# Transformer block: differential attention, gated delta rule, gated mixing, feed-forward

A Trainium2 kernel in raw Bass, and a series of changes to it. Each change is traced through the code, then its result is given.

The kernel streams weight chunks from HBM through four slots: the sync queue loads them, `whi` and `wlo` halves are made, and PE multiplies them into rotating PSUM banks. A turn h runs the delta-rule work of head h (seven levels, then a four-step scan) while it prepares head a = h + 1: attention scores, softmax, short convolutions and decay. PE interleaves the projection products with this work through `f.step`, in the shares given by the STEPS tuples. ACT does exponentials, logarithms and copies out of PSUM, and DVE does the elementwise work. Counting semaphores, with values computed from the head, level and scan index, order every hand-over between engines.

## The inputs

The reference program's inputs, by name, type and shape:

~~~text
x: float32 [1, 512, 1024]
p: float32 [1, 1, 512, 256]
w_in: float32 [1, 1024, 9232]
attn_norm: float32 [1, 1024]
qnorm_a: float32 [1, 64]
knorm_a: float32 [1, 64]
lam_a: float32 [1, 4, 64]
subln_a: float32 [1, 128]
rel_bias: float32 [32, 8]
conv_b: float32 [1, 4, 3072]
a_log_b: float32 [1, 8]
dt_bias_b: float32 [1, 8]
onorm_b: float32 [1, 128]
w_br_a: float32 [1, 1024, 1024]
w_br_b: float32 [1, 1024, 1024]
w_out: float32 [1, 1024, 1024]
ffn_norm: float32 [1, 1024]
w_up: float32 [1, 1024, 5632]
conv_ff: float32 [1, 3, 5632]
conv_ff_bias: float32 [1, 5632]
w_down: float32 [1, 2816, 1024]
ple_norm: float32 [1, 1024]
w_ple_gate: float32 [1, 1024, 1024]
w_ple_proj: float32 [1, 256, 1024]
~~~

## The kernel

This version passes the check below. Parts that the changes do not touch are left out, as marked.

~~~python
import math
from contextlib import ExitStack
import numpy as np
import concourse.bass as bass
from concourse import mybir
F32 = mybir.dt.float32
F32R = mybir.dt.float32r
ALU = mybir.AluOpType
ACT = mybir.ActivationFunctionType
AX_X = mybir.AxisListType.X
P = 128
T = 512
NT = T // P
D = 1024
KD = D // P
H = 8
HEAD = 64
LEVELS = (1, 2, 4, 8, 16, 32, 64)
NL = len(LEVELS)
STEPS = ((3, 2, 1, 1, 2), (2,) * 6, (1, 1, 1, 1, 1, 1), (3, (1, 1), (1, 1), (1, 1), (1, 1)), (4, 8))
STEPS_LEAD = ((8, 1, 1, 1, 2), (1,) * 6, (1, 1, 1, 1, 1, 1), (2, (1, 1), (1, 1), (1, 1), (1, 1)), (4, 6))
STEPS_LATE = ((4, 2, 1, 1, 2), (2,) * 6, (0, 0, 0, 0, 0, 0), (2, (1, 0), (1, 0), (1, 0), (1, 0)), (0, 0))
STEPS_LAST = ((4, 4, 4, 2, 2), (3,) * 6, (3, 3, 3, 3, 3, 3), (3, (1, 1), (1, 1), (1, 1), (1, 1)), (0, 0))
FF = 2816
KF = FF // P
PLE = 256
KP = PLE // P
PIECE = 2
EPS = 1e-6
NEG = -1e30
LAM_INIT = 0.8 - 0.6 * math.exp(0.0)
COLS = {"qa": 0, "ka": D, "va": 2 * D, "qb": 3 * D, "kb": 4 * D, "vb": 5 * D, "zb": 6 * D,
        "ba": 7 * D, "g0": 7 * D + 16, "g1": 8 * D + 16}
C_ID, C_FLIP, C_CUM, C_HALF, C_ONES, C_MASK, C_LEVEL, C_HOT = 0, 1, 2, 3, 4, 5, 6, 13
CONST_COLS = C_HOT * P + 384
LINE = 384
PA_ATTN, PA_FFN, PA_PLE, PA_CONV, PA_QN, PA_KN, PA_SUB, PA_ON = 0, 8, 16, 24, 120, 121, 122, 123
PA_TAP = (128, 128 + 44, 256)
PA_FBIAS = 256 + 44
# ... lines 40 to 42 left out
    def put(n, a):
        c[:, n * P:(n + 1) * P] = a
# ... lines 45 to 77 left out
    def at(self, n, turn=0):
        turn, n = turn + n // len(self.slots), n % len(self.slots)
        s, b = self.slots[n], self.banks[n]
        return Chunk(turn * len(self.slots) + (self.first + n), s,
                     turn * self.slots.count(s) + (self.slot0.get(s, 0) + self.slots[:n].count(s) + 1),
                     b, turn * self.banks.count(b) + (self.bank0.get(b, 0) + self.banks[:n].count(b)))
TURN = ("qb", "kb", "vb", "zb", "qa", "ka", "va")
LEAD = ("qb", "kb", "vb", "qa", "ka", "va")
LATE = ("qb", "kb", "vb", "zb")
LAST = ("zb",)
HEAD_BANKS = (1, 0, 2)
AHEAD = {"qa": 2, "ka": 2, "va": 2, "qb": 1, "kb": 1, "vb": 1, "zb": 0}
# ... lines 90 to 93 left out
        def heads(n):
            k = self.count - 4
            return Segment(self, 1, [(self.count + i) % 4 for i in range(n)], [HEAD_BANKS[(k + i) % 3] for i in range(n)])
# ... lines 97 to 113 left out
FFN_PARTS = (8, 8, 6)
FFN_FIRST = (0, 8, 16)
FFN_ORDER = (("up", 0), ("up", 1), ("down", 0), ("up", 2), ("down", 1), ("down", 2))
FFN_HALF = (0, 1, 0)
def build(nc, x, p, w_in, attn_norm, qnorm_a, knorm_a, lam_a, subln_a, rel_bias, conv_b, a_log_b,
# ... lines 119 to 122 left out
    with ctx:
        def sb(name, shape, dt=F32, stack=ctx):
            return stack.enter_context(nc.sbuf_tensor(name, shape, dt))
        sems = {}
        def sem(name):
            if name not in sems:
                sems[name] = ctx.enter_context(nc.semaphore(name))
            return sems[name]
# ... lines 131 to 138 left out
        def const(n):
            return sq[:, n * P:(n + 1) * P]
# ... lines 141 to 209 left out
        bank = [ctx.enter_context(nc.psum_tensor(f"bank{b}", [P, T], F32)) for b in range(8)]
        def tiles(b):
            return bank[b][:, :].rearrange("p (t c) -> p t c", c=P)
        def lane(a, n, odd):
            return a.rearrange("p (b two m) -> p b two m", two=2, m=LEVELS[n])[:, :, odd, :]
        def packed(b, n, odd, t=None):
            at = odd * (T // 2)
            a = bank[b][:, at:at + T // 2] if t is None else bank[b][:, at + t * 64:at + t * 64 + 64]
            return a.rearrange("p (b m) -> p b m", m=LEVELS[n])
        dram_line = nc.dram_tensor("bias_line", (H, LINE), F32, kind="Internal").ap()
# ... lines 220 to 225 left out
        def gt(n):
            return gates[:, n, :, :]
        def gcols(n, h):
            return gates[:, n, :, bass.ds(h, 1)]
        def dyn(t, i):
            return t[:, bass.ds(i, 1), :].rearrange("p a t -> p (a t)")
        def col(n, i=None):
            return pt[:, n:n + 1] if i is None else pt[:, bass.ds(i + n, 1)]
# ... lines 234 to 237 left out
        IN_BANKS = (3, 4, 5, 1, 2)
        @block.sync
        def _(sp):
            def load(c, w, col0, k=KD, row0=0):
                if not isinstance(c.number, int):
                    split = sp.to_reg(c.number - 3)
                    sp.wait_ge(sem("consts_in"), 16)
                    sp.wait_ge(low_ready, split)
                elif c.number > 3:
                    sp.wait_ge(low_ready, c.number - 3)
                src = w[row0:row0 + k * P, bass.ds(col0, P)].rearrange("(k p) n -> p k n", p=P)
                sp.dma_start(raw[c.slot][:, 0:k, :], src).then_inc(arrived[c.slot], 16)
# ... lines 250 to 265 left out
                sp.dma_start(prow[row:row + src.shape[0], plane, :], src).then_inc(sem("params_in"), 16)
            for half_ in range(2):
                for row, src in ((PA_QN, qnorm_a), (PA_KN, knorm_a)):
                    sp.dma_start(prow[row:row + 1, 0, half_ * 64:half_ * 64 + 64], src).then_inc(sem("params_in"), 16)
            sp.dma_start(hot[:, :], consts[0:33, C_HOT * P:]).then_inc(sem("small_in"), 16)
            sp.dma_start(tab[0:32, :], rel_bias).then_inc(sem("small_in"), 16)
            sp.dma_start(lamr[:, :, :], lam_a[0].partition_broadcast(P)).then_inc(sem("small_in"), 16)
            sp.dma_start(alog[:, :], a_log_b[0].partition_broadcast(P)).then_inc(sem("small_in"), 16)
            sp.dma_start(dtb[:, :], dt_bias_b[0].partition_broadcast(P)).then_inc(sem("small_in"), 16)
            load(stream.ba.at(0), w_in0, COLS["ba"])
            for n, name in enumerate(("qa", "ka", "va")):
                load(stream.first.at(n), w_in0, COLS[name])
            for n, name in enumerate(LEAD[:3]):
                load(stream.lead.at(n), w_in0, COLS[name] + (AHEAD[name] - 1) * P)
            sp.wait_ge(sem("line_ready"), 1)
            sp.dma_start(dram_line, line[:, :]).then_inc(sem("line_out"), 16)
            sp.wait_ge(sem("line_out"), 16)
            skew = bass.AP(tensor=dram_line.tensor, offset=0, ap=[[1, P], [LINE, H], [1, 256]])
            sp.dma_start(slope[:, :, :], skew).then_inc(sem("slope_in"), 16)
            for n, name in enumerate(LEAD[3:]):
                load(stream.lead.at(3 + n), w_in0, COLS[name] + (AHEAD[name] - 1) * P)
            for h in range(H - 2):
                for n, name in enumerate(TURN):
                    load(stream.heads[h].at(n), w_in0, h * P + (COLS[name] + AHEAD[name] * P))
            for n, name in enumerate(LATE):
                load(stream.late.at(n), w_in0, COLS[name] + (H - 2 + AHEAD[name]) * P)
            load(stream.last.at(0), w_in0, COLS["zb"] + (H - 1) * P)
            for seg, gate, branch in ((stream.mix_a, COLS["g0"], bra0), (stream.mix_b, COLS["g1"], brb0)):
                with sp.Fori(0, KD // 2) as n:
                    for q in range(2):
# ... lines 296 to 304 left out
            for name, part in FFN_ORDER:
                if name == "up":
# ... lines 307 to 310 left out
                    if part == 0:
                        sp.wait_ge(product_ready, stream.up[0].first)
                        sp.dma_start(p_tok[:, :, :], p[0, 0].rearrange("(t q) c -> q t c", q=P)).then_inc(sem("p_in"), 16)
                else:
# ... lines 315 to 331 left out
        def _(pool):
            def split(c, k=KD):
                pool.wait_ge(high_ready, c.number + 1)
                for k0 in range(0, k, PIECE):
                    ks = slice(k0, min(k0 + PIECE, k))
                    ins = pool.tensor_tensor(wlo[c.slot][:, ks, :], raw[c.slot][:, ks, :],
                                             whi[c.slot][:, ks, :].bitcast(F32), ALU.subtract)
                ins.then_inc(low_ready, 1)
            def both(c):
                if isinstance(c.number, int):
                    come, multiplied = c.arrival * 16, c.number - 3
                else:
                    come, multiplied = pool.to_reg(c.arrival * 16), pool.to_reg(c.number - 3)
                    pool.wait_ge(sem("consts_in"), 16)
                pool.wait_ge(arrived[c.slot], come)
                pool.wait_ge(product_ready, multiplied)
                pool.tensor_copy(whi[c.slot][:, :, :], raw[c.slot][:, :, :]).then_inc(high_ready, 1)
                split(c)
            for c in [stream.ba.at(0)] + [stream.first.at(n) for n in range(3)] + [stream.lead.at(n) for n in range(3)]:
                split(c)
            for n in range(3, 6):
                both(stream.lead.at(n))
            for h in range(H - 2):
                for n in range(7):
                    both(stream.heads[h].at(n))
            for n in range(4):
                both(stream.late.at(n))
            both(stream.last.at(0))
            for n in range(8 + 3):
                both(stream.mix_a.at(n))
            split(stream.mix_a.at(8 + 3))
# ... lines 363 to 376 left out
        def _(pe):
            for name in ("a_turned", "a_scores"):
                pe.sem_inc(sem(name), 1)
            def gemm(c, x_hi, x_lo, k=KD, x0=0, more=None, ready=None):
# ... lines 381 to 393 left out
                if more is not None:
                    mm = more(acc)
                mm.then_inc(product_ready, 1)
                yield
            def run(*gens):
# ... lines 399 to 402 left out
                def __init__(self, *gens):
                    self.gens = list(gens)
                def step(self, n=1):
                    for _ in range(n):
                        while self.gens:
                            try:
                                next(self.gens[0])
                                break
                            except StopIteration:
                                self.gens.pop(0)
# ... lines 413 to 421 left out
            pe.transpose(bank[7][:, 2 * P:2 * P + 88], prow[0:88, 2, :], ident[0:88, 0:88]).then_inc(sem("params_T"), 1)
            pe.matmul(bank[6][0:H, 0:LINE], tab[:, :], hot[:, :], start=True, stop=True).then_inc(sem("line_mm"), 1)
            for c in range(KD):
                if c == 0:
# ... lines 426 to 440 left out
            for n in range(H // 2):
                if n >= 2:
                    pe.wait_ge(sem("bias_ready"), n - 1)
                pe.matmul(bank[6 + n % 2][:, :], flip, slope[:, 2 * n:2 * n + 2, :].rearrange("p a b -> p (a b)"),
                          start=True, stop=True).then_inc(sem("bias_mm"), 1)
            run(gemm(stream.first.at(2), hn_hi, hn_lo))
            pe.wait_ge(sem("g_ready"), 1)
            gg = gates[:, G_G, :, :].rearrange("p t h -> p (t h)")
            pe.matmul(bank[5][:, 64:96], cum, gg, start=True, stop=True)
            pe.matmul(bank[5][:, 96:128], ones, gg, start=True, stop=True).then_inc(sem("g_sums"), 1)
            def qk_sum(h, n, c):
                pe.wait_ge(sem("a_sq"), h * 2 + (n + 1))
                pe.matmul(bank[c.bank][:, :], half, sqr[n][:, :], start=True, stop=True).then_inc(sem("a_sum"), 1)
            def v_turn(h):
                pe.wait_ge(sem("va_raw"), h + 1)
# ... lines 456 to 477 left out
            def attend(h):
                pe.wait_ge(sem("a_wT"), h * 4 + 4)
                pe.wait_ge(sem("va_ready"), h + 1)
                for t in range(NT):
                    mm = pe.matmul(bank[3][:, t * P:T], va[:, t * P:(t + 1) * P], wT[:, t, t * P:T],
                                   start=(t == 0), stop=(t == NT - 1), skip_group_check=True)
                mm.then_inc(sem("a_out"), 1)
            def b_sum(h, n):
# ... lines 486 to 488 left out
                else:
                    pe.wait_ge(sem("b_ln"), h * 2 + 1)
                pe.matmul(bank[6][:, :], ones, sqb[n][:, :], start=True, stop=True).then_inc(sem("b_sum"), 1)
            def rows(h, plane, done):
                for t in range(NT):
                    mm = pe.transpose(tiles(6)[:, t, :], gates[:, plane, t, h:h + 1].to_broadcast([P, P]), ident)
                mm.then_inc(sem(done), 1)
            def ob_sum(h):
                pe.wait_ge(sem("ob_sq"), h + 1)
                pe.matmul(bank[5][:, :], ones, sqo[:, :], start=True, stop=True).then_inc(sem("ob_sum"), 1)
            def turn(h, at, fill, delta=True, attention=True, more_a=True, steps=STEPS):
                a = h + 1
# ... lines 501 to 511 left out
                if delta:
                    if h > 0:
                        pe.wait_ge(sem("ob_scaled"), h)
                        pe.wait_ge(sem("ob_sq"), h)
                    for t in range(NT):
                        s = slice(t * P, (t + 1) * P)
# ... lines 518 to 522 left out
                if delta:
                    pe.wait_ge(sem("ct"), h * NL + 1)
                    for t in range(NT):
                        mm = pe.transpose(tiles(7)[:, t, :], ct[0][:, t, :], ident)
# ... lines 527 to 539 left out
                for n in range(1, NL):
                    if delta:
                        pe.wait_ge(sem("ct"), h * NL + (n + 1))
                        pe.wait_ge(sem("xi"), h * (NL - 1) + n)
                        for t in range(NT):
                            mm = pe.matmul(tiles(7)[:, t, :], ct[n % 2][:, t, :], xi[:, t, :], start=True, stop=True)
                        mm.then_inc(sem("level_u"), 1)
                    f.step(first[n - 1])
                    if delta:
                        pe.wait_ge(sem("ui"), h * (NL - 1) + n)
                        pe.wait_ge(sem("xt"), h * NL + n)
                        if n == 1 and h > 0:
                            pe.wait_ge(sem("ob_sum_read"), h)
                        if n < NL - 1:
                            for t in range(NT):
                                pe.matmul(packed(5, n, 0, t), xt[:, t, :], lane(ui[:, t, :], n, 0), start=True, stop=True)
                        for t in range(NT):
                            mm = pe.matmul(packed(5, n, 1, t), ui[:, t, :], lane(xt[:, t, :], n, 1), start=True, stop=True)
                        mm.then_inc(sem("level_vt"), 1)
                    f.step(second[n - 1])
                    if n == 1 and delta:
                        pe.wait_ge(sem("vb_ready"), h + 1)
                        pe.wait_ge(sem("kb_read"), h + 1)
                        for t in range(NT):
                            mm = pe.transpose(tiles(6)[:, t, :], vb[:, t * P:(t + 1) * P], ident)
# ... lines 565 to 573 left out
                    if n == 4 and attention:
                        pe.wait_ge(sem("g_rows_read"), a + 1)
                        pe.wait_ge(sem("eg"), a + 1)
                        rows(a, G_BETA, "b_rows")
                    if n in (5, 6) and attention:
                        b_sum(a, n - 5)
                if delta:
                    pe.wait_ge(sem("xt"), h * NL + NL)
                    for t in range(NT):
                        mm = pe.matmul(tiles(5)[:, t, :], kbe[:, t, :], xt[:, t, :], start=True, stop=True)
                    mm.then_inc(sem("w_mm"), 1)
                    pe.wait_ge(sem("turned_read"), h + 1)
                    for t in range(NT):
                        mm = pe.matmul(tiles(7)[:, t, :], xt[:, t, :], vbt[:, t, :], start=(t == 0), stop=True,
                                       skip_group_check=True)
                    mm.then_inc(sem("u_mm"), 1)
                f.step(scan[0])
                if attention:
                    turn_w(a, 3)
                    v_turn(a)
                for t in range(NT):
                    ts = slice(t * P, (t + 1) * P)
                    if delta and t > 0:
                        pe.wait_ge(sem("state"), h * 3 + t)
                        pe.matmul(tiles(7)[:, t, :], wt_[:, t, :], state[:, :], start=False, stop=True,
                                  skip_group_check=True).then_inc(sem("ws"), 1)
                        pe.matmul(bank[6][:, ts], state[:, :], qeg[:, t, :], start=True, stop=False, skip_group_check=True)
                    f.step(scan[1 + t][0])
                    if delta:
                        pe.wait_ge(sem("vnew"), h * NT + (t + 1))
                        if t == 0:
                            pe.wait_ge(sem("w_copied"), h + 1)
                            if attention:
                                pe.wait_ge(sem("b_ln"), a * 2 + 2)
                        if t < NT - 1:
                            pe.matmul(bank[5][:, 0:P], kdec[:, t, :], us[:, t, :], start=True, stop=True).then_inc(sem("kv"), 1)
                        mm = pe.matmul(bank[6][:, ts], us[:, t, :], at_[:, t, :], start=(t == 0), stop=True, skip_group_check=True)
                        if t == NT - 1:
                            mm.then_inc(sem("ob_mm"), 1)
                    f.step(scan[1 + t][1])
                    if t == 0 and attention:
                        attend(a)
                    if t == 1 and attention:
                        pe.wait_ge(sem("oa_sq"), a + 1)
                        pe.matmul(bank[4][:, :], ones, pr[1][:, :], start=True, stop=True).then_inc(sem("oa_sum"), 1)
                for n, name in enumerate(("qa", "ka")):
                    f.step(late[n])
                    if more_a:
                        qk_sum(h + 2, n, at(name))
                f.rest()
            def fill_of(seg, names, h=0):
                return [gemm(seg.at(n, h), hn_hi, hn_lo) for n in range(len(names))]
            def place(seg, names, h=0):
                return lambda name: seg.at(names.index(name), h)
# ... lines 628 to 697 left out
            def ple(n, q):
                run(gemm(stream.ple.at(2 * q, n), hn_hi, hn_lo))
                run(gemm(stream.ple.at(2 * q + 1, n), p_hi, p_lo, KP))
# ... lines 701 to 709 left out
        def _(act):
            act.sem_inc(sem("a_exp"), 1)
            def done(ins, name, value):
                ins.then_inc(sem(name) if isinstance(name, str) else name, 1)
                act.wait_ge(sem(name) if isinstance(name, str) else name, value)
            def rsqrt(dst, src, scale, names, value):
                done(nc.scalar.activation(dst, src, ACT.Ln, bias=sm[:, 28:29], scale=scale), names[0], value)
                done(nc.scalar.activation(dst, dst, ACT.Exp, scale=-0.5), names[1], value)
# ... lines 718 to 740 left out
            def prep_qk(h, n, c):
                dst = (qa_raw, ka_raw)[n]
                act.wait_ge(product_ready, c.number + 1)
                act.wait_ge(sem("qka_ready"), h * 2 + 1)
                done(nc.scalar.activation(dst[:, :], bank[c.bank][:, :], ACT.Copy), "qka_raw", h * 2 + (n + 1))
                done(nc.scalar.activation(sqr[n][:, :], dst[:, :], ACT.Square), "a_sq", h * 2 + (n + 1))
            def prep_r(h, n, c):
                act.wait_ge(sem("a_sum"), h * 2 + (n + 1))
                done(nc.scalar.activation(sqr[n][:, :], bank[c.bank][:, :], ACT.Ln, bias=sm[:, 28:29], scale=1.0 / 64),
                     bank_free[c.bank], c.uses + 1)
                done(nc.scalar.activation(sqr[n][:, :], sqr[n][:, :], ACT.Exp, scale=-0.5), "a_r", h * 2 + (n + 1))
# ... lines 752 to 755 left out
            def v_copy(h):
                act.wait_ge(sem("va_T"), h + 1)
                done(nc.scalar.activation(va[:, :], bank[4][:, :], ACT.Copy), "va_ready", h + 1)
# ... lines 759 to 762 left out
            def plane(n):
                return gates[:, n, :, :].rearrange("p t h -> p (t h)")
# ... lines 765 to 787 left out
            def keep_w(h, i):
                act.wait_ge(sem("a_turned"), h * 4 + (i + 1) + 1)
                done(nc.scalar.activation(wT[:, 0:i + 1, i * P:(i + 1) * P], tiles(3)[:, 0:i + 1, :], ACT.Copy),
                     "a_wT", h * 4 + (i + 1))
            taken = [0]
            def link(ins):
                taken[0] += 1
                done(ins, "scalar_step", taken[0])
            def sigmoid(s, made, value):
                link(nc.scalar.activation(s, s, ACT.Ln, bias=sm[:, 29:30]))
                done(nc.scalar.activation(s, s, ACT.Exp, scale=-1.0), made, value)
            def first_tap(h, n, c):
                act.wait_ge(product_ready, c.number + 1)
                if h > 0:
                    if n == 0:
# ... lines 803 to 808 left out
            def silu_exp(h, n):
                s = silu[n % 2][:, :]
                act.wait_ge(sem(f"b_conv{n}"), h + 1)
                if n == 0 and h > 0:
                    act.wait_ge(sem("vb_ready"), h)
                if n == 1 and h > 1:
                    act.wait_ge(sem("zb_ready"), h - 1)
                if n == 2:
                    act.wait_ge(sem("b_silu"), h * 2 + 1)
                link(nc.scalar.activation(s, (qb, kb, vb)[n][:, :], ACT.Exp, scale=-1.0))
                sigmoid(s, f"b_sigmoid{n}", h + 1)
            def gate_z(h, c, attention):
                s = silu[1][:, :]
                act.wait_ge(product_ready, c.number + 1)
                if h > 0:
                    act.wait_ge(sem("ob_scaled"), h)
                nc.scalar.activation(zb[:, :], bank[c.bank][:, :], ACT.Copy)
                if attention:
                    act.wait_ge(sem("b_silu"), (h + 1) * 2 + 2)
                else:
                    act.wait_ge(sem("zb_ready"), h)
                done(nc.scalar.activation(s, bank[c.bank][:, :], ACT.Exp, scale=-1.0), bank_free[c.bank], c.uses + 1)
                sigmoid(s, "z_sigmoid", h + 1)
# ... lines 832 to 837 left out
            def turn(h, at, delta=True, attention=True, more_a=True):
# ... lines 839 to 851 left out
                for n in range(1, NL):
                    if delta:
                        act.wait_ge(sem("level_u"), h * (NL - 1) + n)
                        done(nc.scalar.activation(ui[:, :, :], tiles(7), ACT.Copy), "ui", h * (NL - 1) + n)
                    if attention:
# ... lines 857 to 859 left out
                        if n == 3:
                            softmax(a, 2)
                            first_tap(a, 1, at("kb"))
                            act.wait_ge(sem("g_rows"), a + 1)
                            if delta:
                                act.wait_ge(sem("qeg"), h + 1)
# ... lines 866 to 882 left out
                    if n == 2 and not attention:
                        gate_z(h, at("zb"), attention)
                if delta:
                    act.wait_ge(sem("w_mm"), h + 1)
                    done(nc.scalar.activation(wt_[:, :, :], tiles(5), ACT.Copy, scale=-1.0), "w_copied", h + 1)
                if not attention:
                    gate_a(2)
                    gate_a(3)
                if attention:
                    keep_w(a, 3)
                    v_copy(a)
                    b_r(a, 1)
                    if delta and more_a:
                        gate_z(h, at("zb"), attention)
                    silu_exp(a, 2)
                    act.wait_ge(sem("a_out"), a + 1)
                    done(nc.scalar.activation(pr[1][:, :], bank[3][:, :], ACT.Square), "oa_sq", a + 1)
                    if more_a:
                        prep_qk(h + 2, 0, at("qa"))
                    act.wait_ge(sem("oa_sum"), a + 1)
                    rsqrt(pr[1][:, :], bank[4][:, :], 1.0 / P, ("oa_ln", "oa_r"), a + 1)
                    if not more_a:
                        gate_z(h, at("zb"), attention)
                if more_a:
                    prep_r(h + 2, 0, at("qa"))
                    prep_qk(h + 2, 1, at("ka"))
                if delta:
                    act.wait_ge(sem("ob_mm"), h + 1)
                    if h > 0:
                        act.wait_ge(sem("ob_done"), h + 1)
                    done(nc.scalar.activation(sqo[:, :], bank[6][:, :], ACT.Square), "ob_sq", h + 1)
                if more_a:
                    prep_r(h + 2, 1, at("ka"))
                    prep_v(h + 2, at("va"))
            def gate_a(n):
                c, g = stream.mix_a.at(n % 2, n // 2), sqr[n % 2][:, :]
                act.wait_ge(product_ready, c.number + 1)
                if n >= 2:
                    act.wait_ge(sem("ga_used"), n - 1)
                done(nc.scalar.activation(g, bank[c.bank][:, :], ACT.Exp, scale=-1.0), bank_free[c.bank], c.uses + 1)
                done(nc.scalar.activation(g, g, ACT.Ln, bias=sm[:, 29:30]), "ga_log", n + 1)
                done(nc.scalar.activation(g, g, ACT.Exp, scale=-1.0), "ga_made", n + 1)
            def b_r(h, n):
                act.wait_ge(sem("b_sum"), h * 2 + (n + 1))
                rsqrt(sqb[n][:, :], bank[6][:, :], 1.0, ("b_ln", "b_r"), h * 2 + (n + 1))
            def place(seg, names, h=0):
                return lambda name: seg.at(names.index(name), h)
# ... lines 930 to 940 left out
            def mix(seg, n, made, used, ahead):
                for q in range(2):
                    c = seg.at(q, n)
                    act.wait_ge(product_ready, c.number + 1)
                    act.wait_ge(sem(used), n * 2 + (q - 1 + ahead))
                    done(nc.scalar.activation(sg[q][:, :], bank[c.bank][:, :], ACT.Sigmoid), bank_free[c.bank], c.uses + 1)
# ... lines 947 to 955 left out
            for n in range(KD):
                c = stream.out.at(n % 4, n // 4)
                act.wait_ge(product_ready, c.number + 1)
                src = bank[c.bank][:, :]
                done(nc.scalar.activation(x1[:, n, :], src, ACT.Copy), "x1_ready", n + 1)
# ... lines 961 to 964 left out
                if n == 0:
                    act.wait_ge(product_ready, stream.out.first)
                done(nc.scalar.activation(sqn[n % 2][:, :], src, ACT.Square), bank_free[c.bank], c.uses + 1)
                act.sem_inc(sem("n_sq"), 1)
# ... lines 969 to 1004 left out
        def _(dve):
# ... lines 1006 to 1010 left out
            def done(ins, name, value):
                ins.then_inc(sem(name) if isinstance(name, str) else name, 1)
                dve.wait_ge(sem(name) if isinstance(name, str) else name, value)
# ... lines 1014 to 1017 left out
            def section():
                links[0], links[2] = links[0] + links[2], 0
# ... lines 1020 to 1028 left out
            V = nc.vector
# ... lines 1030 to 1055 left out
            c = stream.ba.at(0)
            dve.wait_ge(product_ready, c.number + 1)
            link(V.tensor_copy(ba_sb[:, :], bank[c.bank][0:16, :]))
            done(V.tensor_copy(ba_sb[:, 0:1], ba_sb[:, 0:1]), "ba_copied", 1)
# ... lines 1060 to 1083 left out
            def prep(h, n):
                dve.wait_ge(sem("a_r"), h * 2 + (n + 1))
                dve.wait_ge(sem("a_scores"), h * 4 + 1)
                done(V.scalar_tensor_tensor(out=(qa, ka)[n][:, :], in0=(qa_raw, ka_raw)[n][:, :],
                                            scalar=(gq8, pt[:, PA_KN:PA_KN + 1])[n], in1=sqr[n][:, :],
                                            op0=ALU.mult, op1=ALU.mult), "qka_ready", h * 2 + (n + 1) + 1)
            def maxima(h, i):
                w, near = (i + 1) * P, min(i + 1, 2) * P
                dve.wait_ge(sem("a_scores"), h * 4 + (i + 1) + 1)
                for j in range(2):
                    b = bank[3 + j]
                    ins = V.tensor_tensor(b[:, w - near:w], b[:, w - near:w], bias_of(h, near), ALU.subtract)
                link(ins)
                dve.wait_ge(sem("a_exp"), h * 8 + 2 * i + 1)
                for j in range(2):
                    ins = V.tensor_reduce(ast[:, 2 + j:3 + j], bank[3 + j][:, 0:w], AX_X, ALU.min)
                done(ins, "a_nmax", h * 4 + (i + 1))
            def bias_of(h, near):
                return bias[:, bass.ds(h, 1), 256 - near:256].rearrange("p a b -> p (a b)")
            def combine(h, i):
                w = (i + 1) * P
                dve.wait_ge(sem("a_exp"), h * 8 + (2 * i + 2) + 1)
                link(V.reciprocal(ast[:, 6:8], ast[:, 4:6]))
                link(V.tensor_scalar(pr[1][:, 0:w], pr[1][:, 0:w], ast[:, 7:8], nlam, ALU.mult, ALU.mult))
                done(V.scalar_tensor_tensor(out=pr[0][:, 0:w], in0=pr[0][:, 0:w], scalar=ast[:, 6:7],
                                            in1=pr[1][:, 0:w], op0=ALU.mult, op1=ALU.add), "a_w", h * 4 + (i + 1))
            def conv(h, n, c):
                y, src = (qb, kb, vb)[n], bank[c.bank]
                def tap(j):
                    return col(PA_CONV + 24 * j + 8 * n, h)
                def middle(j):
                    back = 3 - j
                    if j == 2:
                        dve.wait_ge(sem(f"tap{n}"), h + 1)
                    link(V.scalar_tensor_tensor(out=y[:, back:], in0=src[:, 0:T - back], scalar=tap(j),
                                                in1=y[:, back:], op0=ALU.mult, op1=ALU.add))
                def end():
                    done(V.scalar_tensor_tensor(out=y[:, 3:], in0=src[:, 0:T - 3], scalar=tap(0),
                                                in1=y[:, 3:], op0=ALU.mult, op1=ALU.add), bank_free[c.bank], c.uses + 1)
                    dve.sem_inc(sem(f"b_conv{n}"), 1)
                return [lambda: middle(2), lambda: middle(1), end]
            def finish_silu(h, n):
                y = (qb, kb, vb)[n]
                def end():
                    dve.wait_ge(sem(f"b_sigmoid{n}"), h + 1)
                    done(V.tensor_tensor(y[:, :], y[:, :], silu[n % 2][:, :], ALU.mult), *(
                        ("b_silu", h * 2 + (n + 1)) if n < 2 else ("vb_ready", h + 1)))
                return [end]
            def steps(*lists):
                for some in lists:
                    for step in some:
                        step()
            def flat(t):
                return t[:, :, :].rearrange("p t c -> p (t c)")
            def level_mask(n):
                return const(C_LEVEL + n).unsqueeze(1).to_broadcast([P, NT, P])
            def make_ct(h, n):
                done(V.tensor_tensor(ct[n % 2][:, :, :], lt[:, :, :], level_mask(n), ALU.mult), "ct", h * NL + (n + 1))
            def scale_qk(h, n):
                dve.wait_ge(sem("b_r"), h * 2 + (n + 1))
                y = (qb, kb)[n]
                done(V.scalar_tensor_tensor(out=y[:, :], in0=y[:, :], scalar=(P ** -0.5, 1.0)[n], in1=sqb[n][:, :],
                                            op0=ALU.mult, op1=ALU.mult), "qkb_ready", h * 2 + (n + 1))
            def decay(h):
                dve.wait_ge(sem("eg"), h + 1)
                for t in range(NT):
                    ins = V.scalar_tensor_tensor(out=dec[:, t, :], in0=tiles(6)[:, t, :],
                                                 scalar=gates[:, G_CUM, t, h:h + 1], in1=mask,
                                                 op0=ALU.subtract, op1=ALU.add)
                done(ins, "g_rows_read", h + 1)
            def decay_beta(h):
                dve.wait_ge(sem("dec"), h + 1)
                dve.wait_ge(sem("b_rows"), h + 1)
                done(V.tensor_tensor(flat(decb), flat(dec), bank[6][:, :], ALU.mult), "decb", h + 1)
# ... lines 1158 to 1160 left out
            def turn(h, at, delta=True, attention=True, more_a=True):
# ... lines 1162 to 1173 left out
                if delta:
# ... lines 1175 to 1178 left out
                    done(V.tensor_tensor(flat(at_), bank[6][:, :], flat(dec), ALU.mult), "qk_read", h + 1)
                    dve.wait_ge(sem("eg"), h + 1)
                    done(V.tensor_tensor(flat(qeg), qb[:, :], flat(eg), ALU.mult), "qeg", h + 1)
                    dve.wait_ge(sem("kb_T"), h + 1)
                    V.tensor_tensor(kbe[:, :, :], tiles(6), gcols(G_BEG, h).to_broadcast([P, NT, P]), ALU.mult)
                    done(V.tensor_tensor(kdec[:, :, :], tiles(6), gcols(G_KD, h).to_broadcast([P, NT, P]), ALU.mult),
                         "kb_read", h + 1)
                if not attention:
                    low_a(range(4))
                if attention:
                    maxima(a, 1)
                for n in range(1, NL):
                    if delta:
                        if n < NL - 1:
                            make_ct(h, n + 1)
                        dve.wait_ge(sem("level_vt"), h * (NL - 1) + n)
                        if n < NL - 1:
                            done(V.tensor_tensor(lane(flat(xi), n, 0), lane(flat(xi), n, 0), packed(5, n, 0), ALU.subtract),
                                 "xi", h * (NL - 1) + (n + 1))
                        done(V.tensor_tensor(lane(flat(xt), n, 1), lane(flat(xt), n, 1), packed(5, n, 1), ALU.subtract),
                             "xt", h * NL + (n + 1))
                    if n == 1:
                        if attention:
                            combine(a, 1)
                            steps(conv(a, 0, at("qb")))
                    if n == 2:
                        if delta:
                            dve.wait_ge(sem("vb_T"), h + 1)
                            done(V.tensor_tensor(vbt[:, :, :], tiles(6), gcols(G_BETA, h).to_broadcast([P, NT, P]),
# ... lines 1208 to 1210 left out
                        if attention:
                            maxima(a, 2)
                            steps(finish_silu(a, 0))
                    if n == 3 and attention:
                        decay(a)
                        combine(a, 2)
                    if n == 4 and attention:
                        steps(conv(a, 1, at("kb")))
                        maxima(a, 3)
                    if n == 5 and attention:
                        decay_beta(a)
                        steps(finish_silu(a, 1))
                        combine(a, 3)
                    if n == 6 and attention:
                        scale_qk(a, 0)
                    if not attention:
                        if n in (1, 2):
                            low_a(range(2 * n + 2, 2 * n + 4))
                        if n in (4, 5):
                            mix_a(n - 4, stream.mix_a.at(2 + n - 4), sqr[n - 4])
                side = []
                if attention:
                    side = conv(a, 2, at("vb")) + [lambda: scale_qk(a, 1)]
                if delta and (more_a or not attention):
                    side = side + [lambda: finish_z(h)]
                if attention:
                    side = side + finish_silu(a, 2)
                if delta:
                    dve.wait_ge(sem("u_mm"), h + 1)
                    done(V.tensor_copy(us[:, 0, :], tiles(7)[:, 0, :]), "vnew", h * NT + 1)
                for t in range(NT):
                    if delta and t > 0:
                        dve.wait_ge(sem("ws"), h * 3 + t)
                        done(V.tensor_copy(us[:, t, :], tiles(7)[:, t, :]), "vnew", h * NT + t + 1)
                    if side:
                        side.pop(0)()
# ... lines 1247 to 1253 left out
                                 "state", h * 3 + (t + 1))
                    if side:
                        side.pop(0)()
                steps(side)
                if attention:
                    dve.wait_ge(sem("oa_r"), a + 1)
                    done(V.scalar_tensor_tensor(out=dyn(o_a, a),
                                                in0=bank[3][:, :], scalar=gsub, in1=pr[1][:, :],
                                                op0=ALU.mult, op1=ALU.mult), "oa_done", a + 2)
                    if not more_a:
                        finish_z(h)
                if more_a:
                    prep(h + 2, 0)
                if delta:
                    dve.wait_ge(sem("ob_sq"), h + 1)
                    done(V.scalar_tensor_tensor(out=dyn(o_b, h), in0=bank[6][:, :], scalar=col(PA_ON), in1=zb[:, :],
                                                op0=ALU.mult, op1=ALU.mult), "ob_scaled", h + 1)
                if more_a:
                    prep(h + 2, 1)
            def finish_z(h):
                dve.wait_ge(sem("z_sigmoid"), h + 1)
                done(V.tensor_tensor(zb[:, :], zb[:, :], silu[1][:, :], ALU.mult), "zb_ready", h + 1)
            def low_a(chunks):
                for k in chunks:
# ... lines 1278 to 1280 left out
            def mix_a(n, c, gate):
                dve.wait_ge(sem("ga_made"), n + 1)
                dve.wait_ge(product_ready, c.number + 1)
                done(V.tensor_tensor(dyn(o_a, n), gate[:, :], bank[c.bank][:, :], ALU.mult), bank_free[c.bank], c.uses + 1)
                dve.sem_inc(sem("ga_used"), 1)
            def place(seg, names, h=0):
                return lambda name: seg.at(names.index(name), h)
            prep(0, 0)
            prep(0, 1)
            LINKS = {}
# ... lines 1291 to 1307 left out
            def mix_b_turn(n):
                for q in range(2):
                    c, k = stream.mix_b.at(2 + q, n), n * 2 + q
                    dve.wait_ge(sem("gb_made"), n * 2 + (q + 1))
                    dve.wait_ge(product_ready, c.number + 1)
                    done(V.tensor_tensor(sg[q][:, :], sg[q][:, :], bank[c.bank][:, :], ALU.mult), bank_free[c.bank], c.uses + 1)
                    link(V.tensor_tensor(sg[q][:, :], sg[q][:, :], dyn(o_a, k), ALU.add))
# ... lines 1315 to 1327 left out
            def up_turn(part):
                def body(n):
                    for pair in range(2):
                        f = n * 2 + (FFN_FIRST[part] + pair)
                        for q, u in ((0, u0), (1, u1)):
                            c = stream.up[part].at(2 * pair + q, n)
                            src = bank[c.bank]
                            def tap(j):
                                return col(PA_TAP[j] + q * KF, f)
                            dve.wait_ge(product_ready, c.number + 1)
                            done(V.tensor_tensor(vr[:, :], src[:, :], rs[:, :], ALU.mult), bank_free[c.bank], c.uses + 1)
                            link(V.tensor_scalar(u[:, :], vr[:, :], tap(2), col(PA_FBIAS + q * KF, f), ALU.mult, ALU.add))
# ... lines 1340 to 1353 left out
            for name, part in FFN_ORDER:
                if name == "up":
                    if part == 2:
                        dve.wait_ge(product_ready, stream.up[2].first)
                    loop(FFN_PARTS[part] // 2, up_turn(part))
                    if part == 0:
# ... lines 1360 to 1363 left out
                else:
                    def down_turn(n, part=part):
                        for q in range(4):
                            c = stream.down[part].at(q, n)
                            dve.wait_ge(product_ready, c.number + 1)
                            k = n * 4 + q
                            link(V.tensor_tensor(dyn(x1, k), dyn(x1, k), bank[c.bank][:, :], ALU.add))
# ... lines 1371 to 1405 left out
            def ple_turn(n):
                gated(n, 1)
                gated(n, 2)
# ... lines 1409 to 1414 left out
_INS = ["x", "p", "w_in", "attn_norm", "qnorm_a", "knorm_a", "lam_a", "subln_a", "rel_bias", "conv_b",
        "a_log_b", "dt_bias_b", "onorm_b", "w_br_a", "w_br_b", "w_out", "ffn_norm", "w_up", "conv_ff",
        "conv_ff_bias", "w_down", "ple_norm", "w_ple_gate", "w_ple_proj"]
def kernel(**inputs):
# ... lines 1419 to 1423 left out
    args = [nc.dram_tensor(n, a.shape, mybir.dt.from_np(a.dtype), kind="ExternalInput").ap()
            for n, a in arrays.items()]
    args.append(nc.dram_tensor("out_0", (1, T, D), F32, kind="ExternalOutput").ap())
# ... lines 1427 to 1430 left out
~~~

## The check

Each version is built for the chip and then run in the instruction-level simulator with its race detector on. The run must end, and the outputs must be finite and agree with the reference within bounds. A version can fail by a data race (a PSUM bank conflict among them), a semaphore race, a deadlock, NaN or inf, wrong values, a read of memory that it has not written, or a refusal by the build. The simulator fills memory that was never written with NaN and refuses most reads of bytes that still belong to an earlier tile.

## Change 1, to the kernel above

~~~diff
--- before.py
+++ after.py
@@ -19,7 +19,7 @@
 NL = len(LEVELS)
 STEPS = ((3, 2, 1, 1, 2), (2,) * 6, (1, 1, 1, 1, 1, 1), (3, (1, 1), (1, 1), (1, 1), (1, 1)), (4, 8))
 STEPS_LEAD = ((8, 1, 1, 1, 2), (1,) * 6, (1, 1, 1, 1, 1, 1), (2, (1, 1), (1, 1), (1, 1), (1, 1)), (4, 6))
-STEPS_LATE = ((4, 2, 1, 1, 2), (2,) * 6, (0, 0, 0, 0, 0, 0), (2, (1, 0), (1, 0), (1, 0), (1, 0)), (0, 0))
+STEPS_LATE = ((3, 2, 1, 1, 2), (2,) * 6, (0, 0, 0, 0, 0, 0), (1, (1, 0), (1, 0), (1, 0), (1, 0)), (0, 0))
 STEPS_LAST = ((4, 4, 4, 2, 2), (3,) * 6, (3, 3, 3, 3, 3, 3), (3, (1, 1), (1, 1), (1, 1), (1, 1)), (0, 0))
 FF = 2816
 KF = FF // P
@@ -552,7 +552,8 @@
                             pe.wait_ge(sem("ob_sum_read"), h)
                         if n < NL - 1:
                             for t in range(NT):
-                                pe.matmul(packed(5, n, 0, t), xt[:, t, :], lane(ui[:, t, :], n, 0), start=True, stop=True)
+                                mm = pe.matmul(packed(5, n, 0, t), xt[:, t, :], lane(ui[:, t, :], n, 0), start=True, stop=True)
+                            mm.then_inc(sem("level_v"), 1)
                         for t in range(NT):
                             mm = pe.matmul(packed(5, n, 1, t), ui[:, t, :], lane(xt[:, t, :], n, 1), start=True, stop=True)
                         mm.then_inc(sem("level_vt"), 1)
@@ -584,8 +585,7 @@
                     mm.then_inc(sem("w_mm"), 1)
                     pe.wait_ge(sem("turned_read"), h + 1)
                     for t in range(NT):
-                        mm = pe.matmul(tiles(7)[:, t, :], xt[:, t, :], vbt[:, t, :], start=(t == 0), stop=True,
-                                       skip_group_check=True)
+                        mm = pe.matmul(tiles(7)[:, t, :], xt[:, t, :], vbt[:, t, :], start=True, stop=True)
                     mm.then_inc(sem("u_mm"), 1)
                 f.step(scan[0])
                 if attention:
@@ -892,7 +892,7 @@
                     keep_w(a, 3)
                     v_copy(a)
                     b_r(a, 1)
-                    if delta and more_a:
+                    if delta:
                         gate_z(h, at("zb"), attention)
                     silu_exp(a, 2)
                     act.wait_ge(sem("a_out"), a + 1)
@@ -901,8 +901,6 @@
                         prep_qk(h + 2, 0, at("qa"))
                     act.wait_ge(sem("oa_sum"), a + 1)
                     rsqrt(pr[1][:, :], bank[4][:, :], 1.0 / P, ("oa_ln", "oa_r"), a + 1)
-                    if not more_a:
-                        gate_z(h, at("zb"), attention)
                 if more_a:
                     prep_r(h + 2, 0, at("qa"))
                     prep_qk(h + 2, 1, at("ka"))
@@ -1145,7 +1143,7 @@
                 done(V.scalar_tensor_tensor(out=y[:, :], in0=y[:, :], scalar=(P ** -0.5, 1.0)[n], in1=sqb[n][:, :],
                                             op0=ALU.mult, op1=ALU.mult), "qkb_ready", h * 2 + (n + 1))
             def decay(h):
-                dve.wait_ge(sem("eg"), h + 1)
+                dve.wait_ge(sem("g_rows"), h + 1)
                 for t in range(NT):
                     ins = V.scalar_tensor_tensor(out=dec[:, t, :], in0=tiles(6)[:, t, :],
                                                  scalar=gates[:, G_CUM, t, h:h + 1], in1=mask,
@@ -1191,10 +1189,10 @@
                     if delta:
                         if n < NL - 1:
                             make_ct(h, n + 1)
-                        dve.wait_ge(sem("level_vt"), h * (NL - 1) + n)
-                        if n < NL - 1:
+                            dve.wait_ge(sem("level_v"), h * (NL - 2) + n)
                             done(V.tensor_tensor(lane(flat(xi), n, 0), lane(flat(xi), n, 0), packed(5, n, 0), ALU.subtract),
                                  "xi", h * (NL - 1) + (n + 1))
+                        dve.wait_ge(sem("level_vt"), h * (NL - 1) + n)
                         done(V.tensor_tensor(lane(flat(xt), n, 1), lane(flat(xt), n, 1), packed(5, n, 1), ALU.subtract),
                              "xt", h * NL + (n + 1))
                     if n == 1:
@@ -1231,7 +1229,7 @@
                 side = []
                 if attention:
                     side = conv(a, 2, at("vb")) + [lambda: scale_qk(a, 1)]
-                if delta and (more_a or not attention):
+                if delta:
                     side = side + [lambda: finish_z(h)]
                 if attention:
                     side = side + finish_silu(a, 2)
@@ -1260,12 +1258,10 @@
                     done(V.scalar_tensor_tensor(out=dyn(o_a, a),
                                                 in0=bank[3][:, :], scalar=gsub, in1=pr[1][:, :],
                                                 op0=ALU.mult, op1=ALU.mult), "oa_done", a + 2)
-                    if not more_a:
-                        finish_z(h)
                 if more_a:
                     prep(h + 2, 0)
                 if delta:
-                    dve.wait_ge(sem("ob_sq"), h + 1)
+                    dve.wait_ge(sem("ob_mm"), h + 1)
                     done(V.scalar_tensor_tensor(out=dyn(o_b, h), in0=bank[6][:, :], scalar=col(PA_ON), in1=zb[:, :],
                                                 op0=ALU.mult, op1=ALU.mult), "ob_scaled", h + 1)
                 if more_a:
~~~

The change shortens STEPS_LATE, signals level_v for an earlier xi update, gives every u_mm tile start=True, moves the late gate_z and finish_z earlier, and replaces two wait semaphores. Two things are to be checked: whether each bank 7 tile's written-bits are still set at its start=False matmul, and whether PE can issue the late zb product without first needing oa_sq.

The four tiles of bank 7 share one 2 KiB bank. By the PSUM page of the Trainium skill, a group's first matmul clears the written-bits of the whole bank on the quadrants it writes. With four of them only tile 3 keeps its bits, and the `start=False` matmuls overwrite u in tiles 1 and 2. For zb, ACT has `gate_z` ahead of oa_sq, while PE waits for oa_sq at t == 1 and drains what its shares leave in `f.rest()` later, so zb comes first only if the shortened shares reach it.

Both places lie under `delta`. Turn h prepares head a = h + 1, so `decay(0)` runs a turn before any delta work.

There `rows` fills bank 6 on PE. ACT reads it behind `act.wait_ge(sem("g_rows"), a + 1)` to make eg, which is why PE awaits eg before refilling the bank. `decay` no longer waits for eg: one g_rows increment releases ACT and DVE onto bank 6, where `decay` reads all 128 partitions, and no semaphore orders them. Two engines in one bank and quadrant collide, reads included.

Verdict: it fails with a data race.

Result: the version failed with a data race.

~~~text
PsumBankConflict: PSUM bank conflict (core 0): Activation READ(bank6) and the earlier DVE READ(bank6) both use PSUM bank 6, partitions 0-31, and nothing orders them: the earlier instruction is DVE instruction #67 and engine Activation is only synchronized with DVE instructions through #62. Two engines may not access one 2048-byte PSUM bank within the same 32-partition quadrant at the same time, reads included and whether or not their bytes overlap (here partitions 0-127 on DVE and 0-127 on Activation): the bank is one single-ported RAM per partition and the hardware does not arbitrate. On trn2 the NEFF runs to completion and NRT reports TRAINIUM_NC_ERROR_TYPE_PSUM_COLLISION (NRT_EXEC_COMPLETED_WITH_ERR, code 1004), a colliding read can return corrupted data and a colliding Activation or DVE write is mostly dropped; measured for every pairing of a PE write, an Activation read or write and a DVE read or write in one block, clean across quadrants and across banks. Order the two with a semaphore wait, or put them on different banks. (neuron-cc's scheduler fences such pairs, in a pass concourse does not run; Tile serializes the accesses to each PSUM bank.)
[cut]
~~~

## Change 2, to the kernel above

~~~diff
--- before.py
+++ after.py
@@ -603,17 +603,17 @@
                         pe.wait_ge(sem("vnew"), h * NT + (t + 1))
                         if t == 0:
                             pe.wait_ge(sem("w_copied"), h + 1)
-                            if attention:
-                                pe.wait_ge(sem("b_ln"), a * 2 + 2)
                         if t < NT - 1:
                             pe.matmul(bank[5][:, 0:P], kdec[:, t, :], us[:, t, :], start=True, stop=True).then_inc(sem("kv"), 1)
+                        if t == 0 and attention:
+                            pe.wait_ge(sem("b_ln"), a * 2 + 2)
                         mm = pe.matmul(bank[6][:, ts], us[:, t, :], at_[:, t, :], start=(t == 0), stop=True, skip_group_check=True)
                         if t == NT - 1:
                             mm.then_inc(sem("ob_mm"), 1)
                     f.step(scan[1 + t][1])
                     if t == 0 and attention:
                         attend(a)
-                    if t == 1 and attention:
+                    if t == 2 and attention:
                         pe.wait_ge(sem("oa_sq"), a + 1)
                         pe.matmul(bank[4][:, :], ones, pr[1][:, :], start=True, stop=True).then_inc(sem("oa_sum"), 1)
                 for n, name in enumerate(("qa", "ka")):
@@ -889,14 +889,14 @@
                     gate_a(2)
                     gate_a(3)
                 if attention:
+                    b_r(a, 1)
                     keep_w(a, 3)
                     v_copy(a)
-                    b_r(a, 1)
-                    if delta and more_a:
-                        gate_z(h, at("zb"), attention)
                     silu_exp(a, 2)
                     act.wait_ge(sem("a_out"), a + 1)
                     done(nc.scalar.activation(pr[1][:, :], bank[3][:, :], ACT.Square), "oa_sq", a + 1)
+                    if delta and more_a:
+                        gate_z(h, at("zb"), attention)
                     if more_a:
                         prep_qk(h + 2, 0, at("qa"))
                     act.wait_ge(sem("oa_sum"), a + 1)
@@ -1217,8 +1217,8 @@
                     if n == 4 and attention:
                         steps(conv(a, 1, at("kb")))
                         maxima(a, 3)
+                        decay_beta(a)
                     if n == 5 and attention:
-                        decay_beta(a)
                         steps(finish_silu(a, 1))
                         combine(a, 3)
                     if n == 6 and attention:
@@ -1231,10 +1231,10 @@
                 side = []
                 if attention:
                     side = conv(a, 2, at("vb")) + [lambda: scale_qk(a, 1)]
+                if attention:
+                    side = side + finish_silu(a, 2)
                 if delta and (more_a or not attention):
                     side = side + [lambda: finish_z(h)]
-                if attention:
-                    side = side + finish_silu(a, 2)
                 if delta:
                     dve.wait_ge(sem("u_mm"), h + 1)
                     done(V.tensor_copy(us[:, 0, :], tiles(7)[:, 0, :]), "vnew", h * NT + 1)
~~~

The change reorders work within a turn: b_r, gate_z, decay_beta and finish_z move, the first kv matmul precedes the b_ln wait, and oa_sum moves to t == 2. Two things are to be checked: whether gate_z frees the zb bank without PE needing that bank before a_out, and whether decay_beta's dec and b_rows depend on nothing the vector engine issues later.

`HEAD_BANKS` has three banks and TURN puts zb fourth, so va, seventh, reuses zb's bank. ka, sixth, reuses vb's, which DVE frees in `end`, the third `side` entry, popped at t == 1 behind `dve.wait_ge(sem("ws"), h * 3 + t)`. PE issues that ws matmul after `attend(a)`. The printed kernel passes with these same `f.step` shares, so ka and va start behind a_out. It also held oa_sq, awaited at t == 1, behind `gate_z`, so zb is issued by then. `finish_z`, sixth in `side`, runs at t == 2 after the state update.

On DVE, `decay_beta` now precedes the n == 5 updates that raise ct to h * NL + 7, xi to h * (NL - 1) + 6 and xt to h * NL + 6. PE's printed waits for those come at n == 6. Its `rows(a, G_BETA, "b_rows")` comes at n == 4. At n == 5 `b_sum(a, 0)` overwrites the bank 6 rows that `decay_beta` reads, and the printed kernel passes, so dec is raised before PE's n == 6 and needs none of the three. The first kv matmul writes bank 5 behind w_copied, and the b_ln wait still precedes the scan's first bank 6 matmul.

Verdict: it passes the check.

Result: the version passed the check.

## Change 3, on top of change 2

~~~diff
--- before.py
+++ after.py
@@ -613,7 +613,7 @@
                     f.step(scan[1 + t][1])
                     if t == 0 and attention:
                         attend(a)
-                    if t == 2 and attention:
+                    if t == 1 and attention:
                         pe.wait_ge(sem("oa_sq"), a + 1)
                         pe.matmul(bank[4][:, :], ones, pr[1][:, :], start=True, stop=True).then_inc(sem("oa_sum"), 1)
                 for n, name in enumerate(("qa", "ka")):
~~~

The change moves the oa_sq wait and the oa_sum matmul into bank[4] from the end of scan step t == 2 to the end of t == 1. Two things are to be checked: whether oa_sq can be reached using only PE work issued before that wait, b_conv2 included, and whether v_copy has finished reading bank[4] before oa_sum overwrites it.

On ACT, oa_sq follows `b_r(a, 1)`, `keep_w(a, 3)`, `v_copy(a)`, `silu_exp(a, 2)` and the a_out wait. PE issues `b_sum(a, 1)` at n == 6, `turn_w(a, 3)` and `v_turn(a)` before the scan, and `attend(a)` at the end of t == 0. `silu_exp(a, 2)` waits for b_conv2, raised by `end`, the third `side` entry, popped at t == 1 behind ws h * 3 + 1, a matmul PE issues as t == 1 begins. `middle(2)`, first in `side`, needs vb ahead of the state update that PE awaits before that matmul, so vb is issued earlier still. The lead turn has no ws; the printed kernel passes there with this wait at t == 1, the same STEPS_LEAD and the same `silu_exp` ahead of it. `gate_z` stands behind oa_sq, so zb is outside the chain.

`v_copy` reads bank[4] and raises va_ready on completion. `attend(a)` waits for va_ready a + 1 at t == 0, ahead of oa_sum in PE's program, and oa_sq comes from a later ACT instruction. The read of bank[4] is finished before oa_sum writes it.

Verdict: it passes the check.

Result: the version passed the check.
